# A change to a kernel

A Trainium2 kernel in raw Bass for eight cores. Each change is traced through the code before it is run; then its result is given, and at the end why.

## The inputs

From the reference program:

~~~python
D_MODEL = 1024
BATCH = 8
SEQ = 2048
DEPTH = 2
DEC_BATCH = 128
DEC_SEQ = 8
PAST_LEN = 16384
PAGE_SIZE = 128
N_EVEN = (DEPTH + 1) // 2
N_ODD = DEPTH // 2
D_POOL = D_MODEL // 2
POOL_WINDOWS = (2, 4, 8, 16)
N_POOL_GROUPS = len(POOL_WINDOWS)
POOL_GROUP = D_POOL // N_POOL_GROUPS
POOL_BUF = max(POOL_WINDOWS) - 1
D_SCONV = D_MODEL // 2
CONV_W = 3
CONV_BUF = CONV_W - 1
D_PROJ0 = D_POOL + 3 * D_SCONV
D_MIX0 = D_POOL + D_SCONV
D_GATE = D_MODEL
CHUNK = 128
N_SG_HEADS = 8
SG_HEAD = D_GATE // N_SG_HEADS
D_FF = 2816
N_MOD = 6
EPS = 1e-6
kernel_name = "hybrid_pool_sconv_sgmlp_convffn_step"
def setup_inputs(seed: int = 0) -> dict:
    key = jax.random.key(seed)
    ks = jax.random.split(key, 32)
    n = lambda k, s, sc=1.0: jax.random.normal(k, s, jnp.float32) * sc
    return {
        "x_prompt": n(ks[0], (BATCH, SEQ, D_MODEL)),
        "x_sample": n(ks[1], (DEC_BATCH, DEC_SEQ, D_MODEL)),
        "state_pool": n(ks[2], (N_EVEN, DEC_BATCH, POOL_BUF, D_POOL)),
        "state_sconv": n(ks[3], (N_EVEN, DEC_BATCH, CONV_BUF, D_SCONV)),
        "state_ffn": n(ks[4], (DEPTH, DEC_BATCH, CONV_BUF, 2 * D_FF)),
        "c_prompt": n(ks[5], (BATCH, D_MODEL)),
        "c_sample": n(ks[6], (DEC_BATCH, D_MODEL)),
        "norm_mix": 1.0 + n(ks[7], (DEPTH, D_MODEL), 0.02),
        "norm_ffn": 1.0 + n(ks[8], (DEPTH, D_MODEL), 0.02),
        "w_ada": n(ks[9], (DEPTH, D_MODEL, N_MOD * D_MODEL), 0.3 * D_MODEL ** -0.5),
        "b_ada": n(ks[10], (DEPTH, N_MOD * D_MODEL), 0.02),
        "w_in0": n(ks[11], (N_EVEN, D_MODEL, D_PROJ0), D_MODEL ** -0.5),
        "w_pool": n(ks[12], (N_EVEN, N_POOL_GROUPS, POOL_GROUP, POOL_GROUP), POOL_GROUP ** -0.5),
        "s_pool": 1.0 + n(ks[13], (N_EVEN, D_POOL), 0.05),
        "sconv_w": n(ks[14], (N_EVEN, CONV_W, D_SCONV), CONV_W ** -0.5),
        "sconv_b": n(ks[15], (N_EVEN, D_SCONV), 0.02),
        "w_out0": n(ks[16], (N_EVEN, D_MIX0, D_MODEL), D_MIX0 ** -0.5),
        "w_uv1": n(ks[17], (N_ODD, D_MODEL, 2 * D_GATE), D_MODEL ** -0.5),
        "g_v1": 1.0 + n(ks[18], (N_ODD, D_GATE), 0.02),
        "w_s1": n(ks[19], (N_ODD, N_SG_HEADS, CHUNK, CHUNK), CHUNK ** -0.5),
        "b_s1": 1.0 + n(ks[20], (N_ODD, N_SG_HEADS, CHUNK), 0.02),
        "w_out1": n(ks[21], (N_ODD, D_GATE, D_MODEL), D_GATE ** -0.5),
        "ffn_up": n(ks[22], (DEPTH, D_MODEL, 2 * D_FF), D_MODEL ** -0.5),
        "ffn_conv_w": n(ks[23], (DEPTH, CONV_W, 2 * D_FF), CONV_W ** -0.5),
        "ffn_conv_b": n(ks[24], (DEPTH, 2 * D_FF), 0.02),
        "ffn_down": n(ks[25], (DEPTH, D_FF, D_MODEL), D_FF ** -0.5),
        "norm_final": 1.0 + n(ks[26], (D_MODEL,), 0.02),
    }
~~~

## The kernel

This version passes the check below. Parts that the changes do not touch are left out, as marked.

~~~python
import numpy as np
from contextlib import ExitStack
import concourse.bass as bass
import concourse.mybir as mybir
from concourse.bass_utils import run_bass_kernel_spmd
F32 = mybir.dt.float32
BF16 = mybir.dt.bfloat16
AF = mybir.ActivationFunctionType
ALU = mybir.AluOpType
NCORES = 8
D = 1024
SEQ = 2048
# ... lines 13 to 19 stand in the diff
EW = 1188
P_NM, P_NF, P_NFIN, P_BADA, P_SPOOL, P_SCW, P_SCB, P_FCW, P_FCB = 0, 16, 32, 40, 136, 140, 152, 156, 420
NPAR = 508
class _Op:
    __slots__ = ("eng", "fn", "deps", "lidx", "sig", "val", "dma", "lane", "gen", "need", "phase", "nmm")
class Sched:
    ENGS = ("pe", "act", "dve", "pool", "sp")
    CE = ("pe", "act", "dve", "pool")
    def __init__(self, nlanes):
        self.ops = []
        self.eng_ops = {e: [] for e in self.ENGS}
# ... lines 31 to 37 left out
    def _expand(keys):
        out = []
        for k in keys:
            if isinstance(k, tuple) and k[0] == "scr" and len(k) == 2:
                out += [("scr", k[1], 0), ("scr", k[1], 1), ("scr", k[1], 2)]
            else:
                out.append(k)
        return out
    def add(self, eng, fn, reads=(), writes=(), dma=False):
        reads = self._expand(reads)
        writes = self._expand(writes)
        op = _Op()
        op.phase, op.nmm = self.phase, 1
        op.eng, op.fn, op.dma, op.sig, op.val = eng, fn, dma, False, None
        op.lidx = len(self.eng_ops[eng])
        deps = {}
        for k in reads:
            w = self.lw.get(k)
            if w is not None:
                deps[w] = True
        for k in writes:
            w = self.lw.get(k)
            if w is not None and w not in deps:
                deps[w] = False
            for r in self.rd.get(k, ()):
                if r not in deps:
                    deps[r] = False
        if dma:
            nl = self.nlanes[eng]
            i = self.dma_count[eng]
            self.dma_count[eng] += 1
            op.lane, op.gen = i % nl, i // nl
            prev = self.lane_last.get((eng, op.lane))
            if prev is not None:
                deps[prev] = True
            self.lane_last[(eng, op.lane)] = op
        op.deps = deps
        for k in reads:
            self.rd.setdefault(k, []).append(op)
        for k in writes:
            self.lw[k] = op
            self.rd[k] = []
        self.ops.append(op)
        self.eng_ops[eng].append(op)
        return op
    def resolve(self):
        waited = {e: {} for e in self.ENGS}
        for op in self.ops:
# ... lines 86 to 100 left out
            for key, y in best.items():
                if y.dma:
                    if waited[F].get(key, -1) >= y.gen:
                        continue
                    waited[F][key] = y.gen
                else:
                    if waited[F].get(key, -1) >= y.lidx:
# ... lines 108 to 118 left out
    def emit(self, block, handles, sems, lane_sems):
        names = {"pe": "tensor", "act": "scalar", "dve": "vector", "pool": "gpsimd", "sp": "sync"}
        for eng in self.ENGS:
            ops = self.eng_ops[eng]
            def body(e, ops=ops, eng=eng):
                for op in ops:
                    for y in op.need:
                        if y.dma:
                            e.wait_ge(lane_sems[(y.eng, y.lane)], 16 * (y.gen + 1))
                        else:
                            e.wait_ge(sems[y.eng], y.val)
                    ins = op.fn(e)
                    if op.dma:
                        ins.then_inc(lane_sems[(eng, op.lane)], 16)
                    elif op.sig:
                        ins.then_inc(sems[eng], 1)
# ... lines 135 to 137 left out
def build_program():
    nc = bass.Bass("TRN2", target_bir_lowering=False)
    def din(name, shape):
        return nc.dram_tensor(name, list(shape), F32, kind="ExternalInput").ap()
    def dout(name, shape):
        return nc.dram_tensor(name, list(shape), F32, kind="ExternalOutput").ap()
    xp_d = din("xp", [128, 8, SEQ])
    xs_d = din("xs", [128, 8, 128])
    ct_d = din("ct", [128, 8, 17])
# ... lines 147 to 162 left out
    yp_d = dout("yp", [128, 8, SEQ])
    ys_d = dout("ys", [128, 8, 128])
# ... lines 165 to 168 left out
    ofp_d = dout("o_ffn_p", [2, 128, NCH_FF, 2])
    ofs_d = dout("o_ffn_s", [2, 128, NCH_FF, 160])
    osg_d = dout("o_sgv", [128, D])
    es = ExitStack()
    def sb(name, shape, dt=F32):
        return es.enter_context(nc.sbuf_tensor(name, list(shape), dt))
    xa_t = sb("xa", [128, 8, 1152])
    xb_t = sb("xb", [128, 8, 1024])
    ha_t = sb("ha", [128, 8, 1152], BF16)
    hb_t = sb("hb", [128, 8, 1024], BF16)
    R_t = sb("R", [128, NR * RW], BF16)
# ... lines 180 to 189 stand in the diff
    id_t = sb("ident", [128, 128])
    nh_t = sb("nh", [128, 9])
    rs_t = sb("rs", [128, 9])
    rc_t = sb("rc", [128, 16])
    cpool_t = sb("cpool", [128, 4, 15])
    csc_t = sb("csc", [128, 4, 2])
    cffn_t = sb("cffn", [128, NCH_FF, 2])
    opp_t = sb("opp", [128, 4, 15])
    osp_t = sb("osp", [128, 4, 2])
    ffp_t = sb("ffp", [128, NCH_FF, 2])
    ssv_t = sb("ssv", [128, 9])
    rv_t = sb("rv", [128, 9])
    fix_t = sb("fix", [128, 16])
    PP = [es.enter_context(nc.psum_tensor(f"pp{i}", [128, 1024], F32)) for i in range(3)]
    pS = es.enter_context(nc.psum_tensor("pS", [128, 512], F32))
    pN = es.enter_context(nc.psum_tensor("pN", [128, 512], F32))
# ... lines 206 to 208 left out
    def add(eng, fn, reads=(), writes=(), dma=False):
        if mode["emit"]:
            return S.add(eng, fn, reads=reads, writes=writes, dma=dma)
        return None
    pctr = [0]
    def newpair():
        i = pctr[0] % 3
        pctr[0] += 1
        return i
    def PK(i, h=None):
        return [("pp", i, 0), ("pp", i, 1)] if h is None else [("pp", i, h)]
    SK, NK = ("pS",), ("pN",)
# ... lines 221 to 228 stand in the diff
    def EK(i, *parts):
        return [("E", i, p) for p in (parts or (0, 1, 2))]
    def YK(i, *parts):
        return [("Y", i, p) for p in (parts or (0, 1))]
    def esamp(i):
        return E[i][:, 1026:1186].rearrange("p (b w) -> p b w", w=10)
    def Ybf(i):
        return Y[i][:, :].bitcast(BF16)
    def par(c0, n=1):
        return par_t[:, c0:c0 + n]
    def v3(ap):
        return ap.rearrange("p (b s) -> p b s", s=8)
    def modp(c):
        return mod_t[:, c, 0:1]
    A_, B_ = Stream(), Stream()
    for st, i, x, h, w in ((A_, 0, xa_t, ha_t, 1152), (B_, 1, xb_t, hb_t, 1024)):
        st.i, st.x, st.h, st.w, st.samp = i, x, h, w, i == 0
        st.cw = 1184 if st.samp else 1024
    def xK(st, k, *tis):
        return [("x", st.i, k, t) for t in (tis or ((0, 1, 2) if st.samp else (0, 1)))]
    def hK(st, k, *tis):
        return [("h", st.i, k, t) for t in (tis or ((0, 1, 2) if st.samp else (0, 1)))]
    class WStream:
        def __init__(self):
            self.specs = []
            self.reset()
        def reset(self):
            self.i = 0
            self.issued = 0
# ... lines 258 to 263 stand in the diff
            if mode["pass"] == 1:
                self.specs.append(spec)
                return 0
            i = self.i
            self.i += 1
            assert self.specs[i] == spec, (self.specs[i], spec)
            if self.issued <= i:
                self.tick()
            assert self.issued > i, ("weight slots exhausted", spec)
            return self.slot_of[i]
        def free(self, s):
            if mode["emit"]:
                self.later.append(s)
        def tick(self):
            if not mode["emit"]:
                return
            for s in self.later:
# ... lines 281 to 287 stand in the diff
                self._issue(self.specs[self.issued], s)
                self.issued += 1
        def _issue(self, spec, s):
            kind = spec[0]
            n = 2048
            if kind == "ada":
                src = wada_d[spec[1], spec[2]]
            elif kind == "up":
                src = fup_d[spec[1], spec[2]]
            elif kind == "down":
                _, l, q, mp = spec
                n = (THIRD[q + 1] - THIRD[q]) * 256
                src = fdn_d[l, mp][:, THIRD[q] * 256: THIRD[q + 1] * 256]
# ... lines 301 to 303 left out
            else:
                src = {"in0": win0_d, "out0": wout0_d, "uv1": wuv1_d, "out1": wout1_d}[kind][spec[1]]
            add("pool", lambda e, s=s, src=src, n=n: e.dma_start(out=wsl[s][:, 0:n], in_=src),
                writes=[("w", s)], dma=True)
    W = WStream()
    def wap(s, k, mm):
        return wsl[s][:, k * 256 + mm * 128: k * 256 + mm * 128 + 128]
    def gemm(out_ap, okeys, terms, reads, treads=None, start=True, stop=True):
        n = len(terms)
        for i, (l, r) in enumerate(terms):
            rk = list(reads) + (list(treads[i]) if treads is not None else [])
            add("pe", lambda e, l=l, r=r, i=i: e.matmul(out_ap, lhsT=l, rhs=r, start=(start and i == 0),
                                                       stop=(stop and i == n - 1)), reads=rk, writes=okeys)
    def hterms(st, slot, mm, c0, n):
        return [(wap(slot, k, mm), st.h[:, k, c0:c0 + n]) for k in range(8)]
    def h_main(st, slot, mm, pr, tis=(0, 1)):
        for ti in tis:
            gemm(PP[pr][:, ti * 512:(ti + 1) * 512], PK(pr, ti), hterms(st, slot, mm, ti * 512, 512),
                 [("w", slot)], [hK(st, k, ti) for k in range(8)])
    def h_samp(st, slot, mm, c0=0):
        gemm(pS[:, c0:c0 + 128], [SK], hterms(st, slot, mm, 1024, 128), [("w", slot)],
             [hK(st, k, 2) for k in range(8)])
    def act(out, in_, func, reads, writes, **kw):
        add("act", lambda e: e.activation(out=out, in_=in_, func=func, **kw), reads=reads, writes=writes)
    def stt(out, in0, scalar, in1, op0, op1, reads, writes):
        add("dve", lambda e: e.scalar_tensor_tensor(out=out, in0=in0, scalar=scalar, in1=in1, op0=op0, op1=op1),
            reads=reads, writes=writes)
    def tt(out, in0, in1, op, reads, writes, eng="dve"):
        add(eng, lambda e: e.tensor_tensor(out=out, in0=in0, in1=in1, op=op), reads=reads, writes=writes)
    def pcopy(out, in_, reads, writes):
        add("pool", lambda e: e.tensor_copy(out=out, in_=in_), reads=reads, writes=writes)
    def pset(ap, v, writes):
        add("pool", lambda e: e.memset(ap, v), writes=writes)
    def load(out, in_, writes, reads=()):
        add("sp", lambda e: e.dma_start(out=out, in_=in_), reads=reads, writes=writes, dma=True)
    octr = [0]
    def store(out, in_, reads):
        octr[0] += 1
        add("sp", lambda e: e.dma_start(out=out, in_=in_), reads=reads, writes=[("out", octr[0])], dma=True)
    BG = {"early": [], "gens": [], "armed": True, "calls": {}, "subs": {}, "stage": None, "c": 0, "done": 0}
    def bg_stage(name, early, gens, armed):
        assert not BG["gens"] and not BG["early"]
        BG.update(stage=name, early=list(early), gens=list(gens), armed=False, c=0, done=0)
        if armed:
            bg_arm()
    def bg_sub():
        while BG["early"] or (BG["armed"] and BG["gens"]):
            q = BG["early"] or BG["gens"]
            try:
                next(q[0])
                if BG["armed"]:
                    BG["done"] += 1
                return True
            except StopIteration:
                q.pop(0)
        return False
    def pump():
        W.tick()
        if not BG["armed"]:
            bg_sub()
            return
        BG["c"] += 1
# ... lines 366 to 372 stand in the diff
    def bg_arm():
        BG["armed"] = True
    def bg_end():
        assert BG["armed"]
        while bg_sub():
            pass
        BG["calls"][BG["stage"]], BG["subs"][BG["stage"]] = BG["c"], BG["done"]
    def run(gen):
        for _ in gen:
            pass
    bgs_v = bg_t[:, 0:2, :].rearrange("p a b -> p (a b)").rearrange("p (k n) -> p k n", n=128)
    bgk01 = [("bg", 0), ("bg", 1)]
    def sq_main(st, ti, ks):
        off = ti * 512
        for k in ks:
            act(st.h[:, k, off:off + 512], st.x[:, k, off:off + 512], AF.Square, xK(st, k, ti), hK(st, k, ti),
                scale=1.0 / 32)
    def sq_samp(st):
        act(st.h[:, :, 1024:1152], st.x[:, :, 1024:1152], AF.Square, [("x", 0, k, 2) for k in range(8)],
            [("h", 0, k, 2) for k in range(8)], scale=1.0 / 32)
    def sums(st, ti):
        for tb in range(4 if ti < 2 else 1):
            c = ti * 512 + tb * 128
            gemm(pN[:, c // 128:c // 128 + 1], [NK],
                 [(st.h[:, k, c:c + 128], ones_bf[:, 0:1]) for k in range(8)], ["ones"],
                 [hK(st, k, ti) for k in range(8)])
    def rstd_pow(c0, n):
        add("dve", lambda e: e.tensor_scalar(out=rs_t[:, c0:c0 + n], in0=pN[:, c0:c0 + n], scalar1=1.0, scalar2=EPS,
                                             op0=ALU.mult, op1=ALU.add), reads=[NK], writes=[("rs", c0 // 4)])
        tt(rs_t[:, c0:c0 + n], rs_t[:, c0:c0 + n], nh_t[:, 0:n], ALU.pow, [("rs", c0 // 4), "nh"], [("rs", c0 // 4)],
           eng="pool")
    def bcast(ti):
        for tb in range(4 if ti < 2 else 1):
# ... lines 406 to 411 stand in the diff
        if ti < 2:
# ... lines 413 to 420 stand in the diff
                            hK(st, k, ti), bias=modp(sh + k))
# ... lines 422 to 429 stand in the diff
               bgk01 + [("mod", sc + k) for k in range(8)], bgk01)
            yield
# ... lines 432 to 437 stand in the diff
                yield
        if st.samp:
# ... lines 440 to 467 stand in the diff
        if not fst.get("open"):
# ... lines 469 to 499 stand in the diff
            for mm in range(2):
                c = (2 * i + mm) * 17
                gemm(pN[:, c:c + 17], [NK], [(wap(slot, k, mm), sc_t[:, k, :]) for k in range(8)],
                     [("w", slot), "sc"])
            W.free(slot)
        yield
        yield
        c = 2 * s
        ks = [("mod", c + a) for a in range(4)]
        tt(mod_t[:, c:c + 4, :], pN[:, 0:68].rearrange("p (j n) -> p j n", n=17),
           par(P_BADA + l * 48 + c, 4).unsqueeze(2).to_broadcast([128, 4, 17]), ALU.add, [NK, "par"], ks)
        for base, pb in ((8, P_NM), (32, P_NF)):
            if base <= c < base + 8:
                stt(mod_t[:, c:c + 4, :], mod_t[:, c:c + 4, :], 1.0,
                    par(pb + l * 8 + c - base, 4).unsqueeze(2).to_broadcast([128, 4, 17]), ALU.add, ALU.mult,
                    ks + ["par"], ks)
        yield
        yield
    def ada_gens(l, a, b):
        return [g_ada(l, s) for s in range(a, b, 2)]
    def residual(st, m, pr, gate):
        stt(st.x[:, m, 0:1024], PP[pr][:, :], modp(gate + m), st.x[:, m, 0:1024], ALU.mult, ALU.add,
            PK(pr) + xK(st, m, 0, 1) + [("mod", gate + m)], xK(st, m, 0, 1))
    def residual_samp(st, mp, gate):
        m = 2 * mp
        tt(tms_t[:, :, :, :], pS[:, 0:256].rearrange("p (m b s) -> p m b s", m=2, s=8),
           mod_t[:, gate + m:gate + m + 2, 1:17].unsqueeze(3).to_broadcast([128, 2, 16, 8]), ALU.mult,
           [SK, ("mod", gate + m), ("mod", gate + m + 1)], ["tms"])
        xv = st.x[:, m:m + 2, 1024:1152].rearrange("p m (b s) -> p m b s", s=8)
        ks = xK(st, m, 2) + xK(st, m + 1, 2)
        tt(xv, xv, tms_t[:, :, :, :], ALU.add, ["tms"] + ks, ks)
    class Unit:
        def __init__(self, st, spec, mp, rhs, rkeys, srhs, skeys, gate):
# ... lines 533 to 554 stand in the diff
        def dve(self):
# ... lines 556 to 569 stand in the diff
            spec = (kind, mp) if kind != "down" else ("down", l, q, mp)
            out.append(Unit(st, spec, mp, rhs, rk, sr, sk, gate))
        return out
    def flush():
        while Q:
            Q.pop(0).emit()
            pump()
        bg_arm()
    RSP = 8 * RW
    def rsp_f32(off_bytes, n):
        b = RSP * 2 + off_bytes
        return R_t[:, b // 2: b // 2 + 2 * n].bitcast(F32), RK(b, n * 4)
    def mixer0(st):
# ... lines 583 to 586 left out
        slots = {}
        wp = {}
        def P_pre(g):
            ei = g % 3
            if st.i == 0:
                pset(E[ei][:, 0:15], 0.0, EK(ei, 0, 1))
                a, k = exts[g % 2]
                load(ap3(a, 23), stp_d[:, g, :, :], k)
            else:
                pcopy(E[ei][:, 0:15], cpool_t[:, g, :], [("cpool", g)], EK(ei, 0, 1))
        def P_S1(g):
# ... lines 598 to 601 left out
            pr = newpair()
# ... lines 603 to 648 left out
        def P_S2b(g):
# ... lines 650 to 653 left out
            pr = newpair()
# ... lines 655 to 671 left out
        def C_S1(i):
            ei = (i + 1) % 2
            mm = i % 2
# ... lines 675 to 753 left out
    def mixer1_consts2():
# ... lines 755 to 759 left out
        for ap, k in ((wm_ap, WMK), (wb_ap, WBK)):
            add("pool", lambda e, ap=ap: e.affine_select(out=ap, in_=ap, pattern=[[0, 8], [1, 128]],
                                                         compare_op=ALU.is_ge, fill=0.0, base=0, channel_multiplier=-1),
                reads=k, writes=k)
# ... lines 764 to 767 left out
    def mixer1(st):
# ... lines 769 to 772 left out
        def V_S1(jb):
# ... lines 774 to 776 left out
            pr = newpair()
# ... lines 778 to 785 left out
        def V_S2(jb):
            add("dve", lambda e: e.tensor_scalar(out=rv_t[:, jb:jb + 1], in0=ssv_t[:, jb:jb + 1], scalar1=1.0 / D,
                                                 scalar2=EPS, op0=ALU.mult, op1=ALU.add),
                reads=[("ssv", jb)], writes=[("rv", jb)])
# ... lines 790 to 826 left out
        def Z_main(hd):
            pr = newpair()
# ... lines 829 to 839 left out
        def Z_samp(hd):
# ... lines 841 to 844 left out
            tt(vn4[:, hd, 1024:1152], pS[:, 0:128], Y[yi][:, 1024:1152], ALU.mult, [SK] + YK(yi, 1), vnk(hd, 8))
        su = None
        for hd in range(9):
            if hd < 8:
                yi = hd % 3
                if hd % 2 == 0:
                    su = W.get(("uv1", hd // 2))
                pr = newpair()
                h_main(st, su, hd % 2, pr, (0,))
            if hd == 0:
                V_S3(nblk - 1)
            if hd > 0 and st.samp:
                Z_samp(hd - 1)
            if hd < 8:
                h_main(st, su, hd % 2, pr, (1,))
                act(Y[yi][:, 0:1024], PP[pr][:, :], AF.Gelu_apprx_tanh, PK(pr), YK(yi, 0))
            pump()
            if hd > 0:
                Z_main(hd - 1)
            if hd < 8:
                if st.samp:
                    h_samp(st, su, hd % 2)
                    act(Y[yi][:, 1024:1152], pS[:, 0:128], AF.Gelu_apprx_tanh, [SK], YK(yi, 1))
                if hd % 2 == 1:
                    W.free(su)
            pump()
        rhs = [vn4[:, k, 0:1024] for k in range(8)]
        rk = [RK(k * 2304, 2048) for k in range(8)]
        sr = [vn4[:, k, 1024:1152] for k in range(8)]
        sk = [vnk(k, 8) for k in range(8)]
# ... lines 875 to 881 stand in the diff
            return j if c == 0 else 22 + j
        def pre(j, c):
            if j >= 22:
                return
            ei, cc = ub(j, c), cc_of(j, c)
            if st.i == 0:
                pset(E[ei][:, 0:2], 0.0, EK(ei, 0))
                load(E[ei][:, 1026:1186], stf_d[l][:, cc, :], EK(ei, 2))
            else:
                pcopy(E[ei][:, 0:2], cffn_t[:, cc, :], [("cffn", cc)], EK(ei, 0))
        def up(j, c, slot):
# ... lines 893 to 895 left out
            pr = newpair()
            if st.samp:
                h_samp(st, slot, c)
                act(esamp(ei)[:, :, 2:10], v3(pS[:, 0:128]), AF.Copy, [SK], EK(ei, 2))
                store(ofs_d[l][:, cc, :], E[ei][:, 1026:1186], EK(ei, 2))
            h_main(st, slot, c, pr)
            act(E[ei][:, 2:1026], PP[pr][:, :], AF.Copy, PK(pr), EK(ei, 1))
            act(Y[ei][:, 0:n], E[ei][:, 2:2 + n], AF.Identity, EK(ei) + ["par"], YK(ei), scale=par(wb + 2), bias=par(bb))
            t, tk = (cffn_t, "cffn") if st.i == 0 else (ffp_t, "ffp")
            pcopy(t[:, cc, :], E[ei][:, 1024:1026], EK(ei, 1), [(tk, cc)])
        def tap(j, c, tp):
            ei, cc = ub(j, c), cc_of(j, c)
            wb = P_FCW + (l * NCH_FF + cc) * 3
            stt(Y[ei][:, 0:n], E[ei][:, tp:tp + n], par(wb + tp), Y[ei][:, 0:n], ALU.mult, ALU.add,
                EK(ei) + YK(ei) + ["par"], YK(ei))
        def gelu(j):
            yi = ub(j, 0)
            act(Y[yi][:, 0:n], Y[yi][:, 0:n], AF.Gelu_apprx_tanh, YK(yi), YK(yi))
        def mult(j):
            yg, yv = ub(j, 0), ub(j, 1)
            s = slot_n(j)
            tt(Rslot(s, 0, n), Y[yg][:, 0:n], Y[yv][:, 0:n], ALU.mult, YK(yg) + YK(yv), slotK(s, 0, n))
        def third_units(q):
            return slot_units(st, "down", [slot_n(j) for j in range(THIRD[q], THIRD[q + 1])], 40, l, q)
        ncarry = len(Q)
# ... lines 921 to 926 stand in the diff
                tap(j - 1, 0, 0)
            pre(j, 0)
# ... lines 929 to 1001 stand in the diff
        load(xa_t[:, :, 1024:1152], xs_d[:, :, :], [("x", 0, k, 2) for k in range(8)])
        for g in range(2):
            a, k = rsp_f32((4864, 0)[g], 368)
            load(a.rearrange("p (b w) -> p b w", w=23), stp_d[:, g, :, :], k)
            pset(E[g][:, 0:15], 0.0, EK(g, 0, 1))
        for k in range(8):
            load(xa_t[:, k, 512:1024], xp_d[:, k, 512:1024], xK(A_, k, 1))
        pset(ones_bf[:, :], 1.0, ["ones"])
        pset(nh_t[:, :], -0.5, ["nh"])
        pset(id_t[:, :], 1.0, ["ident"])
        add("pool", lambda e: e.affine_select(out=id_t[:, :], in_=id_t[:, :], pattern=[[1, 128]], compare_op=ALU.is_ge,
                                              fill=0.0, base=0, channel_multiplier=-1), reads=["ident"], writes=["ident"])
        add("pool", lambda e: e.affine_select(out=id_t[:, :], in_=id_t[:, :], pattern=[[-1, 128]], compare_op=ALU.is_ge,
                                              fill=0.0, base=0, channel_multiplier=1), reads=["ident"], writes=["ident"])
        for t in range(15):
            pset(rc_t[:, t:t + 1], 1.0 / (t + 1), [("rc", t)])
    def program():
# ... lines 1019 to 1024 stand in the diff
        ada = ada_gens(0, 0, 8)
        for g in ada[:3]:
            run(g)
            W.tick()
# ... lines 1029 to 1057 stand in the diff
        ffn(B_, 0, 7)
        bg_end()
        bg_stage("m1A", [], norm_gens(B_, 0) + ada_gens(1, 20, 24), False)
        mixer1(A_)
        bg_end()
        bg_stage("m1B", [], norm_gens(A_, 1), False)
        mixer1(B_)
        bg_end()
        bg_stage("f1A", [], norm_gens(B_, 1), False)
        ffn(A_, 1, 8)
        bg_end()
        bg_stage("f1B", [], [g_final(A_)], False)
        ffn(B_, 1, 7, last=True)
    for p in range(3):
# ... lines 1072 to 1074 left out
        Q.clear()
        W.later = []
    out_keys = [k for k in S.lw if isinstance(k, tuple) and k[0] == "out"]
    S.add("sp", lambda e: None, reads=out_keys)
# ... lines 1079 to 1094 left out
def kernel(x_prompt, x_sample, state_pool, state_sconv, state_ffn, c_prompt, c_sample,
# ... lines 1096 to 1104 left out
    par = np.zeros((128, NPAR), f32)
# ... lines 1106 to 1135 left out
    for i in range(NCORES):
        sl = slice(16 * i, 16 * i + 16)
        xp = x_prompt[i].T.reshape(8, 128, SEQ).transpose(1, 0, 2)
        xs = x_sample[sl].reshape(128, D).T.reshape(8, 128, 128).transpose(1, 0, 2)
        c17 = np.concatenate([c_prompt[i:i + 1], c_sample[sl]], axis=0)
        ct = c17.T.reshape(8, 128, 17).transpose(1, 0, 2)
# ... lines 1142 to 1180 left out
~~~

## The check

Each version is built for the chip and then run in the instruction-level simulator with its race detector on. The run must end, and the outputs must be finite and agree with the reference within bounds. A version can fail by a data race, a semaphore race, a deadlock, NaN or inf, wrong values, a read of memory that it has not written, or a refusal by the build. The simulator fills memory that was never written with NaN and refuses most reads of bytes that still belong to an earlier tile.

## Change 1, to the kernel above

~~~diff
--- before.py
+++ after.py
@@ -13,7 +13,7 @@
 DFF = 2816
 NCH_FF = 44
 EPS = 1e-6
-NS_W = 8
+NS_W = 7
 THIRD = (0, 8, 15, 22)
 NR = 12
 RW = 1216
@@ -180,10 +180,10 @@
     E = [sb(f"E{i}", [128, EW]) for i in range(3)]
     Y = [sb(f"Y{i}", [128, EW]) for i in range(3)]
     bg_t = sb("bg", [128, 4, 512])
+    rstd_t = sb("rstd", [128, 1152])
     wsl = [sb(f"wsl{i}", [128, 2048], BF16) for i in range(NS_W)]
     tms_t = sb("tms", [128, 2, 16, 8])
     par_t = sb("par_t", [128, NPAR])
-    ct_t = sb("ct_t", [128, 8, 17])
     sc_t = sb("sc_t", [128, 8, 17], BF16)
     mod_t = sb("mod", [128, 48, 17])
     ones_bf = sb("ones_bf", [128, 128], BF16)
@@ -221,8 +221,14 @@
     def RK(b0, nb):
         return [("R", g) for g in range(b0 // 128, (b0 + nb + 127) // 128)]
     def slotK(s, c0=0, n=1184):
+        if s >= NR:
+            return [("hx", s)]
         return RK(s * RW * 2 + c0 * 2, n * 2)
+    ha_flat = ha_t[:, :, :].rearrange("p k n -> p (k n)")
     def Rslot(s, c0, n):
+        if s >= NR:
+            b0 = 6144 + (s - NR) * RW
+            return ha_flat[:, b0 + c0: b0 + c0 + n]
         return R_t[:, s * RW + c0: s * RW + c0 + n]
     def Rsamp(s):
         return R_t[:, s * RW + 1026: s * RW + 1186].rearrange("p (b w) -> p b w", w=10)[:, :, 0:8]
@@ -258,6 +264,7 @@
             self.busy = [None] * NS_W
             self.slot_of = {}
             self.later = []
+            self.limit = 10 ** 6
         def get(self, spec):
             if mode["pass"] == 0:
                 return 0
@@ -281,7 +288,7 @@
                 assert self.busy[s] is not None
                 self.busy[s] = None
             self.later = []
-            while self.issued < len(self.specs) and None in self.busy:
+            while self.issued < min(len(self.specs), self.limit) and None in self.busy:
                 s = self.busy.index(None)
                 self.busy[s] = self.issued
                 self.slot_of[self.issued] = s
@@ -366,7 +373,7 @@
         if mode["pass"] == 0:
             return
         n, c = BG["subs"][BG["stage"]], BG["calls"][BG["stage"]]
-        target = -(-n * BG["c"] // max(1, c - 1))
+        target = -(-n * BG["c"] * 10 // max(1, 9 * c))
         while BG["done"] < target:
             if not bg_sub():
                 break
@@ -406,6 +413,11 @@
             c = ti * 4 + tb
             gemm(pN[:, tb * 128:(tb + 1) * 128], [NK], [(rs_t[:, c:c + 1].to_broadcast([128, 128]), id_t[:, :])],
                  [("rs", 0), ("rs", 1), ("rs", 2), "ident"])
+    def rcopy(ti):
+        n = 512 if ti < 2 else 128
+        act(rstd_t[:, ti * 512:ti * 512 + n], pN[:, 0:n], AF.Copy, [NK], [("rstd", ti)])
+    def rst(ti):
+        return rstd_t[:, ti * 512:ti * 512 + (512 if ti < 2 else 128)]
     def g_apply(st, ti, which):
         sh, sc = (0, 8) if which == 0 else (24, 32)
         off = ti * 512
@@ -413,8 +425,8 @@
             for k0 in range(0, 10, 2):
                 if k0 < 8:
                     for k in (k0, k0 + 1):
-                        stt(bg_t[:, k % 4, :], st.x[:, k, off:off + 512], modp(sc + k), pN[:, 0:512], ALU.mult, ALU.mult,
-                            xK(st, k, ti) + [NK, ("mod", sc + k)], [("bg", k % 4)])
+                        stt(bg_t[:, k % 4, :], st.x[:, k, off:off + 512], modp(sc + k), rst(ti), ALU.mult, ALU.mult,
+                            xK(st, k, ti) + [("rstd", ti), ("mod", sc + k)], [("bg", k % 4)])
                 if k0 >= 2:
                     for k in (k0 - 2, k0 - 1):
                         act(st.h[:, k, off:off + 512], bg_t[:, k % 4, :], AF.Identity, [("bg", k % 4), ("mod", sh + k)],
@@ -422,8 +434,8 @@
                 if k0 < 8:
                     yield
         else:
-            tt(bgs_v, st.x[:, :, 1024:1152], pN[:, 0:128].unsqueeze(1).to_broadcast([128, 8, 128]), ALU.mult,
-               [("x", 0, k, 2) for k in range(8)] + [NK], bgk01)
+            tt(bgs_v, st.x[:, :, 1024:1152], rst(2).unsqueeze(1).to_broadcast([128, 8, 128]), ALU.mult,
+               [("x", 0, k, 2) for k in range(8)] + [("rstd", 2)], bgk01)
             b4 = bgs_v.rearrange("p k (b s) -> p k b s", s=8)
             h4 = st.h[:, :, 1024:1152].rearrange("p k (b s) -> p k b s", s=8)
             tt(b4, b4, mod_t[:, sc:sc + 8, 1:17].unsqueeze(3).to_broadcast([128, 8, 16, 8]), ALU.mult,
@@ -432,6 +444,7 @@
             tt(h4, b4, mod_t[:, sh:sh + 8, 1:17].unsqueeze(3).to_broadcast([128, 8, 16, 8]), ALU.add,
                bgk01 + [("mod", sh + k) for k in range(8)], [("h", 0, k, 2) for k in range(8)])
     def g_stats(st):
+        nt = 3 if st.samp else 2
         for ti in range(2):
             for k0 in (0, 4):
                 sq_main(st, ti, range(k0, k0 + 4))
@@ -440,28 +453,44 @@
             sq_samp(st)
             yield
         yield
-        for ti in range(3 if st.samp else 2):
+        for ti in range(nt):
             sums(st, ti)
         yield
         yield
         rstd_pow(0, 9 if st.samp else 8)
         yield
         yield
+        yield
+        for ti in range(nt):
+            bcast(ti)
+            yield
+            yield
+            rcopy(ti)
+            yield
     def g_norm(st, which):
         yield from g_stats(st)
         for ti in range(3 if st.samp else 2):
-            bcast(ti)
-            yield
-            yield
             yield from g_apply(st, ti, which)
             yield
     def norm_gens(st, which):
         return [g_norm(st, which)]
+    def g_mix(*gens):
+        gens = list(gens)
+        while gens:
+            for g in list(gens):
+                try:
+                    next(g)
+                    yield
+                except StopIteration:
+                    gens.remove(g)
+    def g_seq(gens):
+        for g in gens:
+            yield from g
     fst = {"n": 0}
     stg_a = ha_t[:, :, :].rearrange("p k n -> p (k n)").bitcast(F32)
     def stage_slot(n=1):
         i = fst["n"]
-        if i + n > 9:
+        if i + n > 6:
             i = 0
         fst["n"] = i + n
         ks = [("fs", i + a) for a in range(n)]
@@ -469,31 +498,25 @@
             fst["open"] = True
             ks += [("h", 0, k, t) for k in range(8) for t in range(3)]
         return stg_a[:, i * 512:(i + n) * 512], ks
-    def g_fin_apply(st, ti):
-        off = ti * 512
-        if ti < 2:
+    def fin_one(st, k, c0, n, rs_ap, rkeys):
+        o, ks = stage_slot()
+        stt(o[:, 0:n], st.x[:, k, c0:c0 + n], par(P_NFIN + k), rs_ap, ALU.mult, ALU.mult,
+            xK(st, k, c0 // 512) + rkeys + ["par"], ks)
+        store(yp_d[:, k, st.i * 1024 + c0: st.i * 1024 + c0 + n], o[:, 0:n], ks[:1])
+    def g_final(st):
+        yield from g_stats(st)
+        for ti in range(2):
             for k in range(8):
-                o, ks = stage_slot()
-                stt(o, st.x[:, k, off:off + 512], par(P_NFIN + k), pN[:, 0:512], ALU.mult, ALU.mult,
-                    xK(st, k, ti) + [NK, "par"], ks)
-                store(yp_d[:, k, st.i * 1024 + off: st.i * 1024 + off + 512], o, ks[:1])
+                fin_one(st, k, ti * 512, 512, rst(ti), [("rstd", ti)])
                 if k % 2:
                     yield
-        else:
-            o, ks = stage_slot(2)
-            o3 = o.rearrange("p (k n) -> p k n", n=128)
-            tt(bgs_v, st.x[:, :, 1024:1152], pN[:, 0:128].unsqueeze(1).to_broadcast([128, 8, 128]), ALU.mult,
-               [("x", 0, k, 2) for k in range(8)] + [NK], bgk01)
-            tt(o3, bgs_v, par(P_NFIN, 8).unsqueeze(2).to_broadcast([128, 8, 128]), ALU.mult, bgk01 + ["par"], ks)
-            store(ys_d[:, :, :], o3, ks[:2])
-            yield
-    def g_final(st):
-        yield from g_stats(st)
-        for ti in range(3 if st.samp else 2):
-            bcast(ti)
-            yield
-            yield
-            yield from g_fin_apply(st, ti)
+        o, ks = stage_slot(2)
+        o3 = o.rearrange("p (k n) -> p k n", n=128)
+        tt(bgs_v, st.x[:, :, 1024:1152], rst(2).unsqueeze(1).to_broadcast([128, 8, 128]), ALU.mult,
+           [("x", 0, k, 2) for k in range(8)] + [("rstd", 2)], bgk01)
+        tt(o3, bgs_v, par(P_NFIN, 8).unsqueeze(2).to_broadcast([128, 8, 128]), ALU.mult, bgk01 + ["par"], ks)
+        store(ys_d[:, :, :], o3, ks[:2])
+        yield
     def g_ada(l, s):
         slots = [W.get(("ada", l, s)), W.get(("ada", l, s + 1))]
         for i, slot in enumerate(slots):
@@ -533,22 +556,25 @@
             self.st, self.spec, self.mp, self.gate = st, spec, mp, gate
             self.rhs, self.rkeys, self.srhs, self.skeys = rhs, rkeys, srhs, skeys
             self.prs = []
-        def pe(self):
+        def pe_a(self):
             st, nk = self.st, len(self.rhs)
-            slot = W.get(self.spec)
+            self.slot = slot = W.get(self.spec)
             self.prs = []
             if st.samp:
                 for mm in range(2):
                     gemm(pS[:, mm * 128:(mm + 1) * 128], [SK],
                          [(wap(slot, k, mm), self.srhs[k]) for k in range(nk)], [("w", slot)], self.skeys)
-            for mm in range(2):
-                pr = newpair()
-                self.prs.append(pr)
-                for ti in range(2):
-                    gemm(PP[pr][:, ti * 512:(ti + 1) * 512], PK(pr, ti),
-                         [(wap(slot, k, mm), self.rhs[k][:, ti * 512:(ti + 1) * 512]) for k in range(nk)],
-                         [("w", slot)], self.rkeys)
-            W.free(slot)
+            self.pe_m(0)
+        def pe_b(self):
+            self.pe_m(1)
+            W.free(self.slot)
+        def pe_m(self, mm):
+            pr = newpair()
+            self.prs.append(pr)
+            for ti in range(2):
+                gemm(PP[pr][:, ti * 512:(ti + 1) * 512], PK(pr, ti),
+                     [(wap(self.slot, k, mm), self.rhs[k][:, ti * 512:(ti + 1) * 512]) for k in range(len(self.rhs))],
+                     [("w", self.slot)], self.rkeys)
         def dve_samp(self):
             if self.st.samp:
                 residual_samp(self.st, self.mp, self.gate)
@@ -556,14 +582,16 @@
             for mm in range(2):
                 residual(self.st, 2 * self.mp + mm, self.prs[mm], self.gate)
         def emit(self):
-            self.pe()
+            self.pe_a()
             self.dve_samp()
+            pump()
+            self.pe_b()
             self.dve()
     Q = []
     def slot_units(st, kind, slots, gate, l=None, q=None):
         rhs = [Rslot(s, 0, 1024) for s in slots]
         rk = [slotK(s, 0, 1024) for s in slots]
-        sr = [Rsamp(s) for s in slots]
+        sr = [Rsamp(s) for s in slots] if st.samp else []
         sk = [slotK(s, 1024, 160) for s in slots]
         out = []
         for mp in range(4):
@@ -875,7 +903,7 @@
         Q.extend(Unit(st, ("out1", mp), mp, rhs, rk, sr, sk, 16) for mp in range(4))
     def ffn(st, l, base, last=False):
         n = st.cw
-        slot_n = lambda j: (base + j) % NR
+        slot_n = lambda j: NR + j - 20 if last and j >= 20 else (base + j) % NR
         def ub(j, c):
             return (2 * j + (0 if c == 1 else 1)) % 3
         def cc_of(j, c):
@@ -921,6 +949,7 @@
         nemit = 0
         pre(0, 1)
         for j in range(22):
+            W.tick()
             slot = W.get(("up", l, j))
             if j >= 1:
                 tap(j - 1, 0, 1)
@@ -929,73 +958,123 @@
             up(j, 1, slot)
             if j >= 1:
                 gelu(j - 1)
-            pump()
-            tap(j, 1, 1)
             u = None
-            if j >= 1 and Q:
+            if j >= 1 and Q and not (last and j > 17):
                 u = Q.pop(0)
                 nemit += 1
-                u.pe()
+            if u is not None:
+                pump()
+            tap(j, 1, 1)
+            if u is not None:
+                u.pe_a()
                 u.dve_samp()
+                pump()
+                u.pe_b()
                 pump()
             if j >= 1:
                 mult(j - 1)
             tap(j, 1, 0)
             if u is not None:
                 u.dve()
-            if nemit == ncarry:
-                bg_arm()
-            pump()
             pre(j + 1, 1)
+            W.tick()
             up(j, 0, slot)
             W.free(slot)
+            if u is not None:
+                if nemit == ncarry:
+                    bg_arm()
+                pump()
             for q in range(2):
                 if j == THIRD[q + 1]:
                     Q.extend(third_units(q))
-        assert not Q, len(Q)
-        tap(21, 0, 1)
-        tap(21, 0, 0)
-        gelu(21)
-        mult(21)
         if st.i == 1:
             store(ofp_d[l], ffp_t[:, :, :], [("ffp", c) for c in range(NCH_FF)])
         if not last:
+            assert not Q, len(Q)
+            tap(21, 0, 1)
+            tap(21, 0, 0)
+            gelu(21)
+            mult(21)
             Q.extend(third_units(2))
-        else:
-            bg_end()
+            return
+        bg_end()
+        W.tick()
+        assert len(Q) == 2
+        for i in range(2):
+            u = Q.pop(0)
+            u.pe_a()
+            u.pe_b()
+            if i == 0:
+                tap(21, 0, 1)
+                tap(21, 0, 0)
+                gelu(21)
+                mult(21)
+            u.dve()
             W.tick()
-            slots = [W.get(("down", l, 2, mp)) for mp in range(4)]
-            js = [slot_n(j) for j in range(THIRD[2], 22)]
-            prs = {}
-            for ti in range(2):
-                for m in range(8):
-                    if m % 2 == 0:
-                        pr = newpair()
-                    hh = m % 2
-                    gemm(PP[pr][:, hh * 512:(hh + 1) * 512], PK(pr, hh),
-                         [(wap(slots[m // 2], k, m % 2), Rslot(s, ti * 512, 512)) for k, s in enumerate(js)],
-                         [("w", slots[m // 2])], [slotK(s, ti * 512, 512) for s in js])
-                    xs = st.x[:, m, ti * 512:(ti + 1) * 512]
-                    stt(xs, PP[pr][:, hh * 512:(hh + 1) * 512], modp(40 + m), xs, ALU.mult, ALU.add,
-                        PK(pr, hh) + xK(st, m, ti) + [("mod", 40 + m)], xK(st, m, ti))
-                    sq_main(st, ti, [m])
-                    if ti == 1 and m == 1:
-                        sums(st, 0)
-                        rstd_pow(0, 4)
-                    if ti == 1 and m == 3:
-                        bcast(0)
-                    if ti == 1 and m >= 4:
-                        next(gf, None)
-                if ti == 0:
-                    gf = g_fin_apply(st, 0)
-            run(gf)
-            sums(st, 1)
-            rstd_pow(4, 4)
-            bcast(1)
-            run(g_fin_apply(st, 1))
+        slots = [W.get(("down", l, 2, mp)) for mp in range(4)]
+        js = [slot_n(j) for j in range(THIRD[2], 22)]
+        segs = ((0, 512), (512, 256), (768, 256))
+        fq = []
+        half = [0]
+        def halfbank():
+            if half[0] % 2 == 0:
+                half.append(newpair())
+            half[0] += 1
+            return half[-1], (half[0] - 1) % 2
+        def seg_sums(si):
+            c0, n = segs[si]
+            for c in range(c0, c0 + n, 128):
+                gemm(pN[:, c // 128:c // 128 + 1], [NK], [(st.h[:, k, c:c + 128], ones_bf[:, 0:1]) for k in range(8)],
+                     ["ones"], [[("hs", k, si)] for k in range(8)])
+            add("dve", lambda e, a=c0 // 128, z=(c0 + n) // 128: e.tensor_scalar(
+                out=rs_t[:, a:z], in0=pN[:, a:z], scalar1=1.0, scalar2=EPS, op0=ALU.mult, op1=ALU.add),
+                reads=[NK], writes=[("rst", si)])
+            tt(rs_t[:, c0 // 128:(c0 + n) // 128], rs_t[:, c0 // 128:(c0 + n) // 128], nh_t[:, 0:n // 128], ALU.pow,
+               [("rst", si), "nh"], [("rst", si)], eng="pool")
+        def seg_bcast(si):
+            c0, n = segs[si]
+            if si == 0:
+                bt, bk = pS[:, :], [SK]
+            else:
+                pr, hh = halfbank()
+                bt, bk = PP[pr][:, hh * 512:(hh + 1) * 512], PK(pr, hh)
+            for c in range(0, n, 128):
+                t = (c0 + c) // 128
+                gemm(bt[:, c:c + 128], bk, [(rs_t[:, t:t + 1].to_broadcast([128, 128]), id_t[:, :])],
+                     [("rst", si), "ident"])
+            for k in range(8):
+                fq.append((k, c0, n, bt[:, 0:n], bk))
+        def fin_pop(n):
+            for _ in range(n):
+                if fq:
+                    fin_one(st, *fq.pop(0))
+        for si, (c0, n) in enumerate(segs):
+            for m in range(8):
+                pr, hh = halfbank()
+                gemm(PP[pr][:, hh * 512:hh * 512 + n], PK(pr, hh),
+                     [(wap(slots[m // 2], k, m % 2), Rslot(s, c0, n)) for k, s in enumerate(js)],
+                     [("w", slots[m // 2])], [slotK(s, c0, n) for s in js])
+                xs = st.x[:, m, c0:c0 + n]
+                ti = c0 // 512
+                stt(xs, PP[pr][:, hh * 512:hh * 512 + n], modp(40 + m), xs, ALU.mult, ALU.add,
+                    PK(pr, hh) + xK(st, m, ti) + [("mod", 40 + m)], xK(st, m, ti))
+                act(st.h[:, m, c0:c0 + n], xs, AF.Square, xK(st, m, ti),
+                    [("hs", m, si)] + hK(st, m, ti), scale=1.0 / 32)
+                if si > 0 and m == 2:
+                    seg_sums(si - 1)
+                if si > 0 and m == 6:
+                    seg_bcast(si - 1)
+                if m >= 6 or si == 2:
+                    fin_pop(1)
+        fin_pop(8)
+        seg_sums(2)
+        fin_pop(8)
+        seg_bcast(2)
+        fin_pop(99)
     def setup():
-        load(ct_t[:, :, :], ct_d[:, :, :], ["ct"])
-        act(sc_t[:, :, :], ct_t[:, :, :], AF.Silu, ["ct"], ["sc"])
+        ct_ap = Y[0][:, 0:136].rearrange("p (k n) -> p k n", n=17)
+        load(ct_ap, ct_d[:, :, :], YK(0))
+        act(sc_t[:, :, :], ct_ap, AF.Silu, YK(0), ["sc"])
         load(par_t[:, :], par_d[:, :], ["par"])
         for k in range(8):
             load(xa_t[:, k, 0:512], xp_d[:, k, 0:512], xK(A_, k, 0))
@@ -1019,6 +1098,7 @@
         pctr[0] = 0
         fst.clear()
         fst["n"] = 0
+        W.limit = 9
         W.tick()
         setup()
         sq_main(A_, 0, range(8))
@@ -1029,29 +1109,33 @@
         sums(A_, 0)
         rstd_pow(0, 4)
         run(ada[3])
-        W.tick()
         bcast(0)
+        rcopy(0)
         run(g_apply(A_, 0, 0))
         sq_main(A_, 1, range(8))
         sq_samp(A_)
         sums(A_, 1)
         sums(A_, 2)
         rstd_pow(4, 5)
+        W.limit = 10 ** 6
+        W.tick()
         bcast(1)
+        rcopy(1)
+        bcast(2)
+        rcopy(2)
         run(g_apply(A_, 1, 0))
-        bcast(2)
         run(g_apply(A_, 2, 0))
         for k in range(8):
             load(xb_t[:, k, 0:512], xp_d[:, k, 1024:1536], xK(B_, k, 0), reads=[("mod", 15)])
         for k in range(8):
             load(xb_t[:, k, 512:1024], xp_d[:, k, 1536:2048], xK(B_, k, 1), reads=[("mod", 15)])
-        bg_stage("m0A", [], ada_gens(0, 8, 12) + norm_gens(B_, 0) + ada_gens(0, 12, 20), True)
+        bg_stage("m0A", [], ada_gens(0, 8, 14) + [g_mix(g_norm(B_, 0))] + ada_gens(0, 14, 20), True)
         mixer0(A_)
         bg_end()
-        bg_stage("m0B", [], ada_gens(0, 20, 24) + norm_gens(A_, 1), False)
+        bg_stage("m0B", [], norm_gens(A_, 1), False)
         mixer0(B_)
         bg_end()
-        bg_stage("f0A", ada_gens(1, 0, 8), norm_gens(B_, 1) + ada_gens(1, 8, 12), False)
+        bg_stage("f0A", ada_gens(0, 20, 24) + ada_gens(1, 0, 8), norm_gens(B_, 1) + ada_gens(1, 8, 12), False)
         ffn(A_, 0, 8)
         bg_end()
         bg_stage("f0B", ada_gens(1, 12, 20), norm_gens(A_, 0), False)
~~~

### Trace

1. The hunks in order.
   - `NS_W` goes from 8 to 7; `rstd_t` [128,1152] f32 is new; `ct_t` is gone.
   - `slotK`/`Rslot` accept s >= 12, mapping to `ha_flat` from element 6144 under key ("hx", s).
   - `WStream.limit` caps prefetch. `pump` gets a new target ratio.
   - `rcopy`/`rst`: the broadcast in `pN` is copied to `rstd_t`; `g_apply` reads that copy. `g_stats` does the broadcasts.
   - `g_mix` and `g_seq` are new. `stage_slot` wraps at 6. `fin_one` and `g_final` are rewritten.
   - `Unit.pe` splits into `pe_a`/`pe_b`, with a pump between.
   - `ffn`: pump and arm positions move, `slot_n` changes for `last`, and there is a new tail in segments 512/256/256 using `pS`, half pairs and `pN`.
   - `setup` loads ct into `Y[0]`. `program` sets limits, adds rcopies and moves `ada_gens(0, 20, 24)` to f0A.

2. Space, per partition. One slot less is -4096 B, `ct_t` is -8*17*4 = -544 B, and `rstd_t` is +1152*4 = +4608 B. The sum is -32 B, so SBUF shrinks. No PSUM tensor is added.

3. Weight slots: can seven run out? Issue order is get order, so `assert self.issued > i` trips only if seven are held at once. In `ffn` the up slot, one unit slot (now held across `pump()`) and a `g_ada` pair make four; `g_ada` frees its pair before its first yield. The tail holds four. The holdings of mixer0 are left out.
   Limit: the first tick issues specs 0..6. `ada[0]` frees two and the following tick issues 7 and 8, stopping at 9. `ada[3]` needs specs 6 and 7, both issued. The limit is lifted before the mixers make a get. Closed for the printed code.

4. ct in `Y[0]`: the load writes `YK(0)` and the Silu reads `YK(0)`. Columns 0:136 lie in the tile, and later writers of Y carry the same keys. Closed.

5. `pN` and `rstd_t`. `bcast(ti)` writes NK, `rcopy` on ACT reads [NK] and writes ("rstd", ti), and `stt(... rst(ti) ...)` reads ("rstd", ti). In `program`, every `bcast` is followed by its `rcopy` before the next write to `pN`. `rstd_pow(4, 5)` covers columns 4..8 under ("rs",1), and `bcast` reads all three rs keys. The generators in a stage run one after another, so an ada cannot land between a bcast and its rcopy; `g_mix` receives a single generator. ScalarE may read PSUM, and the operand is f32. Closed.

6. Pump and arm. `bg_arm()` now sits inside `if u is not None`. Four units are carried into an ffn: `out1` extends Q by four and so does `third_units(2)`; mixer0's push is left out, but `slot_units` makes four. Units come off at j=1..4, so nemit equals ncarry at j=4 and the stage arms. `bg_end`'s assert holds.
   Moved ada: in f0A the early list leads with `ada_gens(0, 20, 24)`, two generators of four subs. Before arming, j=1..3 give 4 pumps each and j=4 gives 3, so 15 subs run and all eight are done by then. The first down unit is popped at j=9, after `THIRD[1]` = 8, and the four down units read mod 40..47. They are already written. `ada_gens(1, 8, 12)` overwrites mod 16..23 only once armed, when the out0 units have been emitted. Closed.

7. Unit split. `self.prs` collects the pair from `pe_a` and the pair from `pe_b`. The pump between them uses only `pN`, and no `newpair` intervenes before `u.dve()`. `pS` is consumed by `dve_samp` before the pump. The slot is freed in `pe_b`. Closed.

8. Q counts. Non-last: third 0 drains at j=9..12 and third 1 at j=16..19, so `assert not Q` holds. Last: `j > 17` blocks, so j=16 and 17 pop two and two remain, matching `assert len(Q) == 2`.
   Those two still read slots (7+8)%12=3 to (7+14)%12=9. Third 2 is j=15..19 at slots 10,11,0,1,2, and j=20,21 at slots 12,13. No slot is overwritten while still wanted.

9. The hx region. Slot 12 is elements 6144..7359 and slot 13 is 7360..8575, inside 8*1152 = 9216. Staging is 6*512 f32 = 6144 bf16 elements, ending where hx begins. Disjoint.
   Suspicion: `mult(20)` writes ha under ("hx",12) with no h key; may A's squares or sums still be using those bytes? `g_final(A_)` has about 29 subs. The armed pumps are 1 at j=4, 16 at j=9..12 and 8 at j=16,17, 25 in all. The target 29*c*10/225 passes 29 by c=23, so `g_final` is finished by j=17, while `mult(20)` is at j=21. On DVE, `rstd_pow`'s tensor_scalar reads NK from the last sums, and the first staged write carries `ks += [("h", 0, k, t) ...]`. DVE therefore waited for PE's reads and, through them, ACT's squares. PE matmuls complete in program order, as the Trainium skill states for TensorE. `mult(20)` follows on DVE. Ordered.

10. Tail banks. `halfbank`: count 0 appends a pair and returns half 0, count 1 returns half 1, count 2 takes a new pair. Each half is one 2 KiB bank with its own key.
   Suspicion: is a broadcast bank overwritten before its eight `fin_one` reads are emitted? Segment 0's lives in `pS`, queued at si=1, m=6. Two pop at m=6,7 and six at si=2, m=0..5, so the queue is empty before `seg_bcast(1)` at m=6. Segment 1's bank is followed by m=7's half and `seg_bcast(2)`'s half, two of six, with `fin_pop(8)` in between. No reuse. Then `fin_pop(99)` empties the rest.
   `fin_one` has in0 in SBUF and in1 in PSUM, so only one PSUM tensor input, which VectorE allows.

11. Tail statistics. The Squares write ("hs", m, si) and hK. `seg_sums(si-1)` runs at the next segment's m=2, after all eight squares are added, and reads those keys. For segment 2 it runs after the loop.
   Its tensor_scalar writes `rs_t` under ("rst", si), while A's bcast read it under ("rs", ...). Is that unordered? The op reads NK written by later PE matmuls, so earlier PE reads of `rs_t` have completed, and A's pool pow precedes those through PE's wait. Columns are 0:4, 4:6 and 6:8. Each `pN` column group completes before the next `start`, so clearing bits loses no partial sum. Closed.

12. Python scope. `for si, (c0, n) in enumerate(segs)` rebinds the `n` that `tap`, `gelu` and `mult` close over, but their last calls, for j=21, precede it and their access patterns are built at the call. The helper functions define their own `n`. `fin_one(st, *fq.pop(0))` gets k, c0, n, ap and key list, matching its parameters. `yp_d` offsets are 1024 + c0 + n, at most 2048.

13. Stores. `fin_one` stores on `ks[:1]` and the ys store uses `ks[:2]`; both are staging keys, so slot reuse waits for the DMA. `g_final` finishes A's stores under those keys before B reuses them. `ofp_d` is stored after the loop, when every ffp column has been copied in `up`.

14. Weighing. No fault survives. The riskiest new access is `mult(20)` writing `ha_flat` under an hx key, closed by the h keys on DVE's first staged write and by the pump count. What remains is in the unprinted mixer code, chiefly slots held with `NS_W` = 7. The forecast is a pass.

Verdict before the run: it passes the check (chance of passing: 87 in 100).

### Result

The version passed the check. It also gave the right result on a Trainium2 chip.

## Why change 1 passed

A near version failed with a data race:

~~~text
RaceCondition: Single-core race (core 0)
READ(hb) without proper synchronization with prior op WRITE(hb) which is Activation instruction #944, but this READ is only synchronized with Activation instructions through #943.
Prior Instruction I-12339 : ACT Activation out=[dt.bfloat16@hb_set:[[8192, 128], [1, 512]]] in=[dt.float32@xb_set:[[8192, 128], [1, 512]], 0, 0.03125, 0] func=ActivationFunctionType.Square 
Current Instruction I-9955 :  PE Matmult out=[dt.float32@pN_set:[[512, 128], [1, 1]]] in=[dt.bfloat16@ones_bf_set:[[128, 128], [1, 1]], dt.bfloat16@hb_set:[[8192, 128], [1, 128]]] start_tensor_calc=True stop_tensor_calc=False tile_size=(128, 128) tile_position=(0, 0) 
~~~

From that version to this one:

~~~diff
--- before.py
+++ after.py
@@ -1026,5 +1026,5 @@
             for c in range(c0, c0 + n, 128):
                 gemm(pN[:, c // 128:c // 128 + 1], [NK], [(st.h[:, k, c:c + 128], ones_bf[:, 0:1]) for k in range(8)],
-                     ["ones"], [("hs", k, si) for k in range(8)])
+                     ["ones"], [[("hs", k, si)] for k in range(8)])
             add("dve", lambda e, a=c0 // 128, z=(c0 + n) // 128: e.tensor_scalar(
                 out=rs_t[:, a:z], in0=pN[:, a:z], scalar1=1.0, scalar2=EPS, op0=ALU.mult, op1=ALU.add),
@@ -1034,11 +1034,15 @@
         def seg_bcast(si):
             c0, n = segs[si]
-            pr, hh = halfbank()
+            if si == 0:
+                bt, bk = pS[:, :], [SK]
+            else:
+                pr, hh = halfbank()
+                bt, bk = PP[pr][:, hh * 512:(hh + 1) * 512], PK(pr, hh)
             for c in range(0, n, 128):
                 t = (c0 + c) // 128
-                gemm(PP[pr][:, hh * 512 + c:hh * 512 + c + 128], PK(pr, hh),
-                     [(rs_t[:, t:t + 1].to_broadcast([128, 128]), id_t[:, :])], [("rst", si), "ident"])
+                gemm(bt[:, c:c + 128], bk, [(rs_t[:, t:t + 1].to_broadcast([128, 128]), id_t[:, :])],
+                     [("rst", si), "ident"])
             for k in range(8):
-                fq.append((k, c0, n, PP[pr][:, hh * 512:hh * 512 + n], PK(pr, hh)))
+                fq.append((k, c0, n, bt[:, 0:n], bk))
         def fin_pop(n):
             for _ in range(n):
~~~

The easiest break is the new tail's statistics. ACT writes each square under `[("hs", m, si)] + hK(st, m, ti)`, and PE's only claim on it in `seg_sums` is `[[("hs", k, si)] for k in range(8)]`. The deciding rule is in the code: `gemm` does `list(treads[i])`. With the inner list this yields the key ("hs", k, si), so `add` finds the Square as last writer.

The near version passed the bare tuple, which `list` splits into three keys, "hs", k and si. No Square writes those, so no wait was derived. The message shows exactly that: a PE read of `hb` into one `pN` column, against a 512-wide Square, #944, with synchronization only through #943. Likely this is segment 0's first Square, and #943 `gelu(21)`, reached through `mult(21)`.

The other hunk cures a second fault, not run alone. In the near version segment 0's broadcast took a half bank at si=1, m=6. Six halves later, at si=2, m=4, the gemm reused it with six of eight `fin_one` reads emitted, so k=6 and 7 would read the wrong data. Here `bt, bk = pS[:, :], [SK]` keeps it out of the rotation.

The trace in hindsight. The forecast was right. Step 11 decided the near version's point, naming the ("hs", m, si) keys as read by `seg_sums`, though it did not test how `list(treads[i])` unpacks them. Step 10 closed the bank reuse, correctly counting two pops at si=1 and six at si=2 before `seg_bcast(1)`. Step 9's 29 subs and 25 armed pumps recount. All the yields of `g_stats` behind the 29 are printed, the one after `sq_main` in the kernel listing. Step 6's four carried units after mixer0 rest on left-out lines, and step 3 leaves mixer0's slot holdings open. The pass settles those for this run: seven slots suffice.

To carry over. Where dependencies come from hand-written keys, expand the key argument through each helper and check that the reader's tuple equals the writer's. For a rotating bank, count the reuses against the reads still queued.
